# A change to a kernel

A Trainium2 kernel in raw Bass. Each change is traced through the code before it is run; then its result is given, and at the end why.

## The inputs

From the reference program:

~~~python
D_MODEL = 1024
BATCH = 1
SEQ = 512
DEPTH = 1
CHUNK = 64
SB_BLOCK = 128
SB_HEADS = 8
SB_HEAD_DIM = 64
SB_WIDTH = SB_HEADS * SB_HEAD_DIM
RET_HEADS = 8
RET_QK_DIM = 64
RET_V_DIM = 128
RET_QK_WIDTH = RET_HEADS * RET_QK_DIM
RET_V_WIDTH = RET_HEADS * RET_V_DIM
IN_COLS = 3 * SB_WIDTH + 2 * RET_QK_WIDTH + 2 * RET_V_WIDTH
N_BRANCHES = 2
ROPE_BASE = 10000.0
N_GROUPS = 4
EXPERTS_PER_GROUP = 4
N_EXPERTS = N_GROUPS * EXPERTS_PER_GROUP
TOP_K_IN_GROUP = 2
D_FF_EXPERT = 512
EPS = 1e-6
HEAD_DIM = 64
MIX_WIDTH = D_MODEL
N_HEADS_A = (MIX_WIDTH // 2) // HEAD_DIM
N_HEADS_B = (MIX_WIDTH // 2) // HEAD_DIM
D_NOPE = HEAD_DIM
D_ROPE = HEAD_DIM // 2
KV_RANK = 2 * HEAD_DIM
V_DIM = HEAD_DIM
IDX_HEADS = 8
IDX_DIM = HEAD_DIM
TOPK_MAX = 256
Q_BLOCK = 128
DILATED_PATTERNS = ((128, 1), (512, 4), (2048, 16))
CROSS_HEADS = 4
CROSS_HEAD_DIM = D_MODEL // CROSS_HEADS
MEM_TOKENS = 256
D_FF = 4 * D_MODEL
ROPE_THETA = 10000.0
NORM_EPS = 1e-6
_drawn_inputs = setup_inputs
def setup_inputs(seed=0):
    out = dict(first_inputs(seed))
    for name, value in second_inputs(seed + 1).items():
        if name != "x":
            out[name + "_2"] = value
    return out
def setup_inputs(seed=0):
    import zlib
    import numpy as np
    out = dict(_drawn_inputs(seed))
    spreads = {}
    factors = {'b_gate': 3.686,
     'ret_norm_g': 3.066,
     'b_group_router': 3.861,
     'b_expert_router': 4.508,
     'norm_mix_g_2': 3.004,
     'kv_norm_g_2': 8.0,
     'norm_cross_g_2': 8.0,
     'norm_mem_g_2': 8.0,
     'norm_mlp_g_2': 9.664,
     'norm_final_g_2': 7.425}
    for name, (base, spread) in spreads.items():
        noise = np.random.default_rng([zlib.crc32(name.encode()), seed]).standard_normal(out[name].shape)
        drawn = base * np.exp(spread * noise) if base else spread * noise
        out[name] = __import__('jax').numpy.asarray(drawn.astype(out[name].dtype))
    for name, factor in factors.items():
        out[name] = (out[name] * factor).astype(out[name].dtype)
    return out
~~~

## The kernel

This version passes the check below. Parts that the changes do not touch are left out, as marked.

~~~python
import numpy as np
import concourse.bass as bass
from concourse import mybir
F32 = mybir.dt.float32
FR = mybir.dt.float32r
I32 = mybir.dt.int32
U32 = mybir.dt.uint32
ACT = mybir.ActivationFunctionType
ALU = mybir.AluOpType
AX = mybir.AxisListType
P = 128
D = 1024
S = 512
KT = D // P
TB = S // P
HEADS = 8
HD = 64
RV = 128
NG, NE = 4, 16
NR = NG + NE
FF = 512
MEM = 256
# ... lines 23 to 34 left out
SEG = {512: 0, 384: 512, 128: 896, 256: 1024}
SPAN = 1280
COLS = {}
# ... lines 38 to 59 left out
def build(nc, d):
    BASE = 16512
    def at(name, kb, shape, dt=F32):
        return nc.alloc_sbuf_tensor_at(name, shape, dt, offset=BASE + int(kb * 1024))
    def sem(name):
        return nc.alloc_semaphore(name)
# ... lines 66 to 76 left out
    ones = at("ones", 129.5, [P, P])
    before = at("before", 130, [P, P])
# ... lines 79 to 83 left out
    def col(name, i=0):
        return cols[:, COLS[name] + i:COLS[name] + i + 1]
    psum = nc.alloc_psum_tensor("psum", [P, 8, 512], F32)
# ... lines 87 to 123 left out
    def dense_sync(sp, name, after=None):
# ... lines 125 to 132 left out
    def dense_pool(pool, name, after=None):
# ... lines 134 to 176 left out
        def __init__(self, done, first=0):
# ... lines 178 to 180 left out
    def dense_pe(pe, name, ah, al, n_tok=S, kts=KT, token_major=False, hooks=None,
                 norm=None):
        n, k = turns(name)
        c0, t0, per = FIRST_CHUNK[name], FIRST_TILE[name], per_chunk(name)
        def body(i):
            for b in range(k):
# ... lines 187 to 190 left out
                for m in range(per):
                    j = per * b + m
                    bank = (t0 + j) % 4
                    pe.wait_ge(bank_free, t0 + j + 1 + k * per * i)
                    for kt in range(kts):
                        if norm and j == 0:
                            norm.wait_split(pe, kt + 1)
# ... lines 198 to 201 left out
                        else:
                            mm = three_pass(pe, psum[:, bank, 0:n_tok], wh[:, m, kt, :], wl[:, m, kt, :],
                                            ah[:, kt, 0:n_tok], al[:, kt, 0:n_tok], kt == 0, kt == kts - 1)
# ... lines 205 to 207 left out
        if hooks:
            for i in range(n):
# ... lines 210 to 219 stand in the diff
            self.x, self.gain, self.n, self.hi, self.lo, self.out, self.bank = x, gain, n_tok, hi, lo, out, bank
            self.u, self.a, self.s = norms["sums"], norms["all"], KT * norms["split"]
            norms["sums"] += sums
            norms["all"] += not deferred
            norms["split"] += hi is not None
            w = n_tok * 4 / 1024
# ... lines 226 to 232 stand in the diff
                self.y = [at(f"{tag}_y{b}", y_kb + w * b, [P, n_tok]) for b in range(3)]
        def gain_of(self, kt):
            return col(self.gain, kt) if isinstance(self.gain, str) else self.gain[:, kt:kt + 1]
        def wait_scaled(self, eng, n):
            eng.wait_ge(n_scaled, KT * self.a + n)
        def wait_split(self, eng, n=KT):
            eng.wait_ge(n_low, self.s + n)
# ... lines 240 to 245 left out
        def act_sum(self, act, arrived, meanwhile=None, root=True):
            if root:
                self.warm_up(act)
            for kt in range(KT):
                arrived(act, kt)
                self.square(act, kt)
            if meanwhile:
                meanwhile()
# ... lines 254 to 279 stand in the diff
                a, b = self.sq
            else:
# ... lines 282 to 290 stand in the diff
            else:
                dve.wait_ge(n_inverted, self.u + 1)
            def low(kt):
                dve.wait_ge(n_high, self.s + kt + 1)
                dve.tensor_tensor(self.lo[:, kt, :], self.y[kt % 3][:, :], self.hi[:, kt, :].bitcast(F32),
                                  ALU.subtract).then_inc(n_low, 1)
            for kt in range(KT):
                if self.hi is not None and kt >= 3:
                    dve.wait_ge(n_low, self.s + kt - 2)
                y = self.y[kt % 3][:, :] if self.hi is not None else self.out[:, kt, :]
                dve.scalar_tensor_tensor(out=y, in0=self.x[:, kt, :], scalar=self.gain_of(kt), in1=self.rstd[:, :],
                                         op0=ALU.mult, op1=ALU.mult).then_inc(n_scaled, 1)
# ... lines 303 to 306 left out
        def high_gained(self, act, kt):
            act.activation(self.hi[:, kt, :], self.x[:, kt, :], ACT.Copy, scale=self.gain_of(kt)).then_inc(n_high, 1)
        def low_gained(self, dve, kt):
            dve.wait_ge(n_high, self.s + kt + 1)
            dve.scalar_tensor_tensor(out=self.lo[:, kt, :], in0=self.x[:, kt, :], scalar=self.gain_of(kt),
                                     in1=self.hi[:, kt, :].bitcast(F32), op0=ALU.mult, op1=ALU.subtract)\
               .then_inc(n_low, 1)
        def wait_inverted(self, eng):
            eng.wait_ge(n_inverted, self.u + 1)
        def pe(self, pe):
            pe.wait_ge(n_added, (KT - 1) * (self.u + 1))
            pe.matmul(psum[:, self.bank, 0:self.n], ones[:, :], self.sum[:, :], start=True, stop=True)\
              .then_inc(n_summed, 1)
    dve_step = sem("dve_step")
    steps = {"dve": 0}
    def link(dve, ins):
# ... lines 323 to 329 stand in the diff
            dve.wait_ge(tile_done, t0 + t + 1)
            dve.tensor_tensor(res[:, t, :], res[:, t, :], psum[:, (t0 + t) % 4, :], ALU.add).then_inc(bank_free, 1)
            if norm and t >= 1 and norm.hi is not None:
                norm.low_gained(dve, t - 1)
            if norm and t >= 2:
                norm.add_square(dve, t - 1)
        if norm:
# ... lines 337 to 344 stand in the diff
        for t in range(KT):
            if t % 2 == 1:
                split_hi(act, c0 + 2 + t // 2, t0 + t + 1)
            act.wait_ge(bank_free, t0 + t + 5)
            if gained:
                gained(t)
# ... lines 351 to 356 left out
    x_landed = [sem(f"x_landed{g}") for g in range(4)]
# ... lines 358 to 360 left out
    cols_landed = sem("cols_landed")
# ... lines 362 to 406 left out
    Z = [flat[:, 1536 * b:1536 * b + SPAN] for b in range(2)]
# ... lines 408 to 413 left out
    def sticks_tensor(pe):
        pe.wait_ge(bank_free, FIRST_TILE["gate_sb"] + 4)
        def scores(h):
            r = HD * (h % 2)
            if h >= 2:
                pe.wait_ge(w_done, h - 1)
            for j in range(TB):
                o, n = span(j)
                mm = pe.matmul(Z[h % 2][:, o:o + n], sb_k[r:r + HD, h // 2, j * P:(j + 1) * P],
                               sb_q[r:r + HD, h // 2, j * P:S], start=(j != 3), stop=True, skip_group_check=True)
            mm.then_inc(z_done, 1)
# ... lines 425 to 435 left out
        def values(h):
# ... lines 437 to 453 left out
    def sticks_vector(dve):
# ... lines 455 to 458 left out
        def low(p):
# ... lines 460 to 467 left out
    def sticks_scalar(act):
# ... lines 469 to 482 left out
        def high(p):
# ... lines 484 to 494 left out
    def sticks_gpsimd(pool):
        def mask(buf, done):
            for j in range(TB):
                o, _ = span(j)
                ins = pool.affine_select(out=buf[:, o:o + P], in_=buf[:, o:o + P], compare_op=ALU.is_gt, fill=0.0,
# ... lines 500 to 508 left out
    ret_q = at("ret_q", 144, [P, 4, S])
    ret_k = at("ret_k", 152, [P, 4, S])
# ... lines 511 to 575 left out
    def gate_scalar(act):
        dense_act(act, "gate_sb", lambda e, i, j, bank: e.activation(
            gate[:, bass.ds(4 * i + j, 1), :], psum[:, bank:bank + 1, :], ACT.Sigmoid,
            bias=cols[:, bass.ds(4 * i + j + COLS["bgate"], 1)]).then_inc(bank_free, 1))
# ... lines 580 to 584 left out
    def gate_vector(dve):
        def gated(e, i, j, bank):
            e.wait_ge(tile_done, FIRST_TILE["sb_out"] + j + 1)
            e.tensor_tensor(mix[:, j, :], psum[:, bank, :], gate[:, j, :], ALU.mult).then_inc(bank_free, 1)
        dve.wait_ge(bank_free, FIRST_TILE["sb_out"] + 4)
        dense_vector(dve, "sb_out", gated)
        rot1.vector(dve, "ret_q", 2)
        rot1.vector(dve, "ret_k", 2)
    def gate_tensor(pe):
        dense_pe(pe, "gate_sb", x_hi, x_lo)
        dense_pe(pe, "sb_out", y_hi, y_lo, kts=4, norm=Parts(y_low))
# ... lines 596 to 608 stand in the diff
        for h in range(2):
            sp.dma_start(dec[h][:, :], d["decay"][h]).then_inc(r_landed[h], 16)
    def retention_sync(sp):
        for h in range(2, HEADS):
            sp.wait_ge(rp_done, h - 1)
            sp.dma_start(dec[h % 2][:, :], d["decay"][h]).then_inc(r_landed[h % 2], 16)
# ... lines 615 to 687 stand in the diff
    g_mul, g_hi, g_lo, m_add, m_hi, m_lo = (
        sem("mix_" + n) for n in ("gated", "gated_high", "gated_low", "sum", "high", "low"))
    mem = at("mem", 176, [P, KT, MEM])
    mem_landed = sem("mem_landed")
    m_high = at("mem_hi", 96, [P, KT, MEM], FR)
    m_low = at("mem_lo", 104, [P, KT, MEM], FR)
    norm_mem = Norm("norm_mem", mem, "mem", 184, n_tok=MEM, hi=m_high, lo=m_low, bank=7, rstd_kb=140, y_kb=141)
    norm2 = Norm("norm2", res, "ffn", 184, deferred=True)
    hn = at("hn", 144, [P, KT, S])
    hn_ready = sem("hn_ready")
    names5 = ("ret_g", "gate_ret", "ret_out", "out")
    def mix_sync(sp):
        sp.wait_ge(rv_done, HEADS)
# ... lines 701 to 710 left out
    def mix_scalar(act):
        t0, c0 = FIRST_TILE["ret_g"], FIRST_CHUNK["ret_g"]
        norm_mem.act_sum(act, lambda e, kt: e.wait_ge(mem_landed, 16), root=False)
        def high(t):
# ... lines 715 to 727 left out
        dense_act(act, "gate_ret", lambda e, i, j, bank: e.activation(
            gate2[:, bass.ds(4 * i + j, 1), :], psum[:, bank:bank + 1, :], ACT.Sigmoid,
            bias=cols[:, bass.ds(4 * i + j + COLS["bgate"] + KT, 1)]).then_inc(bank_free, 1))
        norm_mem.act_root(act)
        t0, c0 = FIRST_TILE["ret_out"], FIRST_CHUNK["ret_out"]
        for t in range(KT):
            act.wait_ge(m_add, t + 1)
            act.activation(x_hi[:, t, :], mix[:, t, :], ACT.Copy).then_inc(m_hi, 1)
            if t % 2 == 1:
                split_hi(act, c0 + 2 + t // 2, t0 + t + 1)
        norm_mem.act_split(act)
        residual_act(act, "out", norm2, root=False, gained=lambda t: act.activation(
            hn[:, t, :], res[:, t, :], ACT.Copy, scale=col("ffn", t)).then_inc(hn_ready, 1))
# ... lines 741 to 747 stand in the diff
               .then_inc(g_lo, 1)
        for t in range(KT):
            dve.wait_ge(bank_free, t0 + t + 5)
            dve.tensor_tensor(g_tmp[t % 4][:, :], g_tmp[t % 4][:, :], ret_y[:, t, :], ALU.mult).then_inc(g_mul, 1)
# ... lines 752 to 758 stand in the diff
            dve.wait_ge(m_hi, t + 1)
            dve.tensor_tensor(x_lo[:, t, :], mix[:, t, :], x_hi[:, t, :].bitcast(F32), ALU.subtract).then_inc(m_lo, 1)
        for t in range(KT):
# ... lines 762 to 767 left out
            dve.tensor_tensor(mix[:, t, :], mix[:, t, :], m_tmp[t % 4][:, :], ALU.add).then_inc(m_add, 1)
            if t >= 1:
# ... lines 770 to 779 stand in the diff
        dense_pe(pe, "out", x_hi, x_lo, norm=Parts(m_lo))
    LISTS = NE * TB + 4
    hn_rows = nc.dram_tensor("hn_rows", [S, D], F32).ap()
    expert_rows = nc.dram_tensor("expert_rows", [2 * S + P, D], F32).ap()
# ... lines 784 to 789 left out
    hn_tok = [at(f"hn_tok{b}", 160 + 4 * b, [P, D]) for b in range(2)]
    w_router = at("w_router", 168, [P, KT, NR])
    _small = [170.0]
    def small(name, shape, dt=F32):
        t = at("r_" + name, _small[0], shape, dt)
        _small[0] += (int(np.prod(shape[1:])) * 4 + 31) // 32 * 32 / 1024
# ... lines 796 to 802 stand in the diff
        ("geq", [NG]), ("gord", [NG]), ("gtop", []), ("gone", [NG]), ("gpen", [NG])))
    ml, eeq, eord, etop = (small(n, [P, TB] + s) for n, s in (("masked", [NE]), ("eeq", [NE]), ("eord", [NE]), ("etop", [])))
    best = small("best", [P, 2, TB])
    eoh = small("eone", [P, 2, TB, NE])
    both = small("both", [P, TB, NE])
# ... lines 808 to 816 left out
    lgt_done, lgt_read = sem("route_logits_t"), sem("route_logits_t_read")
    r_in, lg_done, tr_done, tr_read, hn_stored, gdif_done, gexp_done, edif_done, eexp_done, both_done, rank_done, \
        hot_done, lists_done = (sem("route_" + n) for n in (
# ... lines 820 to 857 left out
    def route_tensor(pe):
# ... lines 859 to 865 left out
        def mean_squares():
            pe.wait_ge(n_added, (KT - 1) * (norm2.u + 1))
            for q in range(TB):
                mm = pe.matmul(psum[:, 6, 256 + q:257 + q], norm2.sum[:, q * P:(q + 1) * P], ones[:, 0:1],
                               start=(q == 0), stop=(q == TB - 1), skip_group_check=True)
# ... lines 871 to 877 stand in the diff
        def rows(q):
            for half in range(2):
# ... lines 880 to 909 left out
    def route_scalar(act):
        def rows(q):
            for half in range(2):
# ... lines 913 to 915 left out
                act.activation(hn_tok[q % 2][:, half * 512:(half + 1) * 512], psum[:, 4 + half, :], ACT.Copy,
                               scale=tok_rstd[:, q:q + 1]).then_inc(tr_read, 1)
            act.wait_ge(tr_read, 2 * (q + 1))
            act.dma_start(hn_rows[q * P:(q + 1) * P, :], hn_tok[q % 2][:, :])\
               .then_inc(hn_half[q] if q < 2 else hn_stored, 16)
# ... lines 921 to 928 stand in the diff
        dense_act(act, "k_mem", lambda e, i, j, bank: e.activation(
            kc_out[:, 4 * i + j, :], psum[:, bank, 0:MEM], ACT.Copy).then_inc(bank_free, 1),
            hooks={0: lambda: [rows(2), rows(3)]})
        act.wait_ge(gdif_done, 1)
        act.activation(gexp[:, :, :], gdif[:, :, :], ACT.Exp).then_inc(gexp_done, 1)
        act.wait_ge(edif_done, 1)
        act.activation(eexp[:, :], edif[:, :], ACT.Exp).then_inc(eexp_done, 1)
        dense_act(act, "v_mem", lambda e, i, j, bank: e.activation(
            vc_out[:, j % 2, 512 * i + 256 * (j // 2):512 * i + 256 * (j // 2) + 256], psum[:, bank, 0:256],
            ACT.Copy).then_inc(bank_free, 1), ahead=False)
        act.wait_ge(hn_stored, 32)
    def route_vector(dve):
        def first_best(values, top, eq, order, otop, one, nth, n):
            link(dve, dve.tensor_reduce(top, values, AX.X, ALU.max))
            link(dve, dve.tensor_tensor(eq[:, :, :], values, wide(top, [P, TB, n], 2), ALU.is_equal))
# ... lines 944 to 951 stand in the diff
        for q in range(TB):
            ins = dve.scalar_tensor_tensor(out=lg[:, q, :], in0=psum[:, 6, q * NR:(q + 1) * NR],
                                           scalar=tok_rstd[:, q:q + 1], in1=b_router[:, :], op0=ALU.mult, op1=ALU.add)
        link(dve, ins)
# ... lines 956 to 963 left out
        for q in range(TB):
            ins = dve.tensor_tensor(ml4[:, q], ml4[:, q], wide(gpen[:, q, :], [P, NG, 4], 2), ALU.add)
        link(dve, ins)
        first_best(ml[:, :, :], best[:, 0, :], eeq, eord, etop, eoh[:, 0], ranks[:, NG:NG + NE], NE)
        link(dve, dve.scalar_tensor_tensor(out=ml[:, :, :], in0=eoh[:, 0], scalar=-2 * BIG, in1=ml[:, :, :],
                                           op0=ALU.mult, op1=ALU.add))
# ... lines 970 to 975 left out
        for k in range(2):
            ins = dve.tensor_tensor(pick[:, k], psum[:, 6, 0:TB * NE].rearrange("p (q e) -> p q e", e=NE),
                                    eoh[:, k], ALU.mult)
        link(dve, ins)
        for k in range(2):
            ins = dve.tensor_reduce(rank[:, k, :], pick[:, k], AX.X, ALU.add)
# ... lines 982 to 987 left out
        link(dve, dve.scalar_tensor_tensor(out=slot[:, :, :], in0=w1[:, :, :], scalar=-float(P),
                                           in1=rank[:, :, :], op0=ALU.mult, op1=ALU.add))
# ... lines 990 to 994 left out
        for v in range(TB):
            ins = dve.tensor_tensor(list_hot[:, :, v, :], tagged[:, :, :, :].rearrange("p k q e -> p (k q) e"),
# ... lines 997 to 1077 left out
    y_stored = [sem(f"moe_y_stored{b}") for b in range(2)]
    tr = [sem(f"moe_x_transposed{b}") for b in range(2)]
    tr_high = sem("moe_x_high")
    tr_ev = [sem(f"moe_x_low{b}") for b in range(2)]
    moe_high, moe_low, moe_used, y_free, silu_done, h_ready, ht_done, ht_high, ht_read, yy_read, credits = (
        sem("moe_" + n) for n in ("high", "low", "used", "y_free", "silu", "hidden", "hidden_t", "hidden_t_high",
# ... lines 1084 to 1086 left out
    def expert_loop(eng, body):
        n_rounds = rounds_of(eng)
        with eng.Fori(0, n_rounds) as r:
            with eng.Fori(0, PAIRS) as i:
                body(r * PAIRS + i, i, r)
# ... lines 1092 to 1098 stand in the diff
        def _(sp):
            sp.wait_ge(kv_moved, 32)
# ... lines 1101 to 1303 left out
    yrow = [[at(f"yrow{k}{q}", 144 + 4 * (4 * k + q), [P, D]) for q in range(TB)] for k in range(2)]
    ysum = at("ysum", 176, [P, TB, D])
    yrows_landed = [sem(f"yrows_landed{q}") for q in range(TB)]
# ... lines 1307 to 1319 stand in the diff
        @block.sync
        def _(sp):
# ... lines 1322 to 1330 left out
        def _(dve):
# ... lines 1332 to 1349 left out
            add(7)
            dve.wait_ge(esum_sq, 2 * TB)
# ... lines 1352 to 1359 stand in the diff
                pool.wait_ge(yt_added, 2 * q + 2)
                if q >= 2:
                    pool.wait_ge(esq_done, 2 * (q - 1))
                pool.tensor_tensor(hg[q % 2][:, :, :], res[:, :, q * P:(q + 1) * P],
                                   wide(cols[:, COLS["end1"]:COLS["end1"] + KT], [P, KT, P], 2), ALU.mult)\
                    .then_inc(hg_done, 1)
# ... lines 1366 to 1368 left out
        def _(act):
            for q in range(TB):
                act.wait_ge(yt_added, 2 * q + 2)
                if q >= 1:
                    act.wait_ge(esum_sq, 2 * q - 1)
                act.activation(esq[0][:, :, :], res[:, :, q * P:(q + 1) * P], ACT.Square).then_inc(esq_done, 1)
                act.wait_ge(hg_done, q + 1)
                if q >= 1:
                    act.wait_ge(esum_sq, 2 * q)
                act.activation(esq[1][:, :, :], hg[q % 2][:, :, :], ACT.Square).then_inc(esq_done, 1)
                if q < RING:
# ... lines 1380 to 1387 stand in the diff
                for m in range(2):
                    pe.wait_ge(esq_done, 2 * q + m + 1)
                    for kt in range(KT):
                        mm = pe.matmul(psum[:, 5 + m, q * P:(q + 1) * P], ones[:, :], esq[m][:, kt, :],
                                       start=(kt == 0 and q == 0), stop=(kt == KT - 1), skip_group_check=True)
                    mm.then_inc(esum_sq, 1)
# ... lines 1394 to 1410 left out
    bias = at("kept_bias", 178, [P, SPAN])
# ... lines 1412 to 1415 left out
    top8 = at("top8", 207.25, [P, 8])
    q_i = at("q_idx", 80, [P, 4, S])
# ... lines 1418 to 1425 stand in the diff
    rot2 = Rotary("rot2", (96, 104), [("q_idx", 2, 8), ("q_rope", 1, 16), ("q_b", 2, 8), ("k_b", 2, 8)])
    kc_t = [at(f"keys_t{b}", 170 + 2 * b, [P, S]) for b in range(2)]
    proj_in, kv_steps, ct_done, ct_read, ql_done, \
        ql_read, li_done, li_relu, li_added, li_masked, x1_done, wi_read, wi_turned, wi_ready, k_rotated, k_moved = (
            sem("proj_" + n) for n in (
# ... lines 1431 to 1436 left out
    def project_sync(sp):
# ... lines 1438 to 1441 left out
        sp.dma_start(bias[:, o:o + P], d["causal"][:, o:o + P]).then_inc(proj_in, 16)
# ... lines 1443 to 1479 left out
    def project_scalar(act):
# ... lines 1481 to 1483 left out
        act.activation(kv_sq[:, :], psum[:, KEYS_T % 4, :], ACT.Square).then_inc(bank_free, 1)
        act.wait_ge(tile_done, KEYS_T + 2)
        act.activation(wi[96:96 + HEADS, :], psum[96:96 + HEADS, (KEYS_T + 1) % 4, :], ACT.Copy,
                       scale=HEADS ** -0.5 * HD ** -0.5).then_inc(wi_read, 1)
        split_hi(act, KEYS_C + 2, KEYS_T + 2)
# ... lines 1489 to 1495 stand in the diff
        def q_nope(e, i, j, bank):
            e.activation(q_a[0:HD, 2 * j, :], psum[0:HD, bank, :], ACT.Copy)
            e.activation(q_a[HD:P, 2 * j + 1, :], psum[HD:P, bank, :], ACT.Copy).then_inc(bank_free, 1)
# ... lines 1499 to 1506 left out
        act.activation(c_tok[:, :, :].rearrange("p q c -> p (q c)"), psum[:, 7, :], ACT.Copy).then_inc(ct_read, 1)
        for h in range(HEADS):
            r = HD * (h % 2)
            act.wait_ge(ql_done, h + 1)
            act.activation(k_a[r:r + HD, h, :], psum[r:r + HD, 4 + h % 4, :], ACT.Copy).then_inc(ql_read, 1)
        dense_act(act, "q_rope")
        act.wait_ge(k_moved, 32)
        for src, r, odd in ((k_both, HD, 0), (k_r, 0, 1)):
            for h in range(odd, HEADS, 2):
                ins = act.activation(k_a[r:r + 32, h, :], src[r:r + 32, :], ACT.Copy)
        ins.then_inc(ql_read, 1)
        for name in ("q_b", "k_b"):
            dense_act(act, name)
        dense_act(act, "v_b", lambda e, i, j, bank: e.activation(
            v_b[:, j % 4, 256 * (j // 4):256 * (j // 4) + 256], psum[:, bank, 0:256], ACT.Copy).then_inc(bank_free, 1))
    def project_vector(dve):
# ... lines 1523 to 1525 left out
        dve.wait_ge(tile_done, KEYS_T + 2)
        dve.wait_ge(wi_read, 1)
# ... lines 1528 to 1534 stand in the diff
        rot2.vector(dve, "q_idx", 2)
# ... lines 1536 to 1543 stand in the diff
        dve.wait_ge(wi_ready, 1)
        for u, (qt, h, o, n) in enumerate(INDEX):
            dve.wait_ge(li_relu, u + 1)
            if h == 0:
                dve.tensor_scalar(bias[:, o:o + n], relu[u % 2][:, 0:n], w_eff[:, qt, h:h + 1], None, ALU.mult)\
# ... lines 1549 to 1563 left out
        done = 0
        for upto, turn in turns8:
            for qt in rounds8[done:upto]:
                keep_eight(qt)
            done = upto
# ... lines 1569 to 1574 left out
    def project_tensor(pe):
# ... lines 1576 to 1589 left out
        pe.matmul(psum[:, 4, :], ones[:, :], kv_sq[:, :], start=True, stop=True).then_inc(kv_steps, 1)
        for q in range(TB):
            mm = pe.transpose(psum[:, 5, q * HEADS:(q + 1) * HEADS], wi[96:96 + HEADS, q * P:(q + 1) * P],
                              ident[96:96 + HEADS, 96:96 + HEADS])
        mm.then_inc(wi_turned, 1)
# ... lines 1595 to 1601 stand in the diff
            r = HD * (h % 2)
            if u >= 4:
# ... lines 1604 to 1608 left out
        pe.wait_ge(kv_steps, KV_NORMED)
# ... lines 1610 to 1640 left out
    def attend_tensor(pe):
        def scores(h):
            for qt in reversed(range(TB)):
                if h >= 2 and qt >= TB - 2:
                    pe.wait_ge(t_read, 2 * (h - 1) - (qt == TB - 1))
                n = P * (qt + 1)
                o = SEG[n]
                out, q = Z[h % 2][:, o:o + n], slice(qt * P, (qt + 1) * P)
                if h < HEADS:
                    lhs, rhs = q_a[:, h, q], k_a[:, h, 0:n]
                else:
                    r, g = HD * (h % 2), h % HEADS // 2
                    lhs, rhs = q_b[r:r + HD, g, q], k_b[r:r + HD, g, 0:n]
                mm = pe.matmul(out, lhs, rhs, start=(qt != 0), stop=True, skip_group_check=True)
            mm.then_inc(s_done, 1)
# ... lines 1656 to 1666 left out
        def values(h):
# ... lines 1668 to 1677 left out
            for j in range(TB):
# ... lines 1679 to 1682 left out
                mm = pe.matmul(out[:, S - n:S], lhs, prob_t[h % 2][:, o:o + n], start=(j == 0), stop=(j == TB - 1),
                               skip_group_check=True)
# ... lines 1685 to 1708 left out
    def attend_vector(dve):
        def low(p):
# ... lines 1711 to 1713 left out
        def softmax(h):
            b = h % 2
            scale = (HD + 32) ** -0.5 if h < HEADS else HD ** -0.5
# ... lines 1717 to 1723 left out
            for lo, hi, blocks in ((0, S, (3,)), (S, SPAN, (0, 1, 2))):
                link(dve, dve.tensor_tensor(score[b][:, lo:hi], Z[b][:, lo:hi], (bias if h < HEADS else dil_bias)[:, lo:hi],
                                            ALU.add))
                for qt in blocks:
                    n = P * (qt + 1)
                    ins = dve.tensor_reduce(smax[b][:, qt:qt + 1], score[b][:, SEG[n]:SEG[n] + n], AX.X, ALU.max)
# ... lines 1730 to 1732 left out
        def normalise(h):
# ... lines 1734 to 1737 left out
            for qt in range(2):
                n = P * (qt + 1)
                ins = dve.tensor_scalar(score[b][:, SEG[n]:SEG[n] + n], score[b][:, SEG[n]:SEG[n] + n],
# ... lines 1741 to 1752 left out
    def attend_scalar(act):
        def high(p):
            act.wait_ge(av_done, 2 * p + 2)
            act.activation(y_hi[:, p, :], psum[:, 7, :], ACT.Copy).then_inc(av_high, 1)
        def exp(h):
            b = h % 2
            scale = (HD + 32) ** -0.5 if h < HEADS else HD ** -0.5
            act.wait_ge(s_read, 2 * h + 1)
            for qt in reversed(range(TB)):
# ... lines 1762 to 1764 left out
                ins = act.activation(score[b][:, SEG[n]:SEG[n] + n], score[b][:, SEG[n]:SEG[n] + n], ACT.Exp,
                                     bias=snmax[b][:, qt:qt + 1], scale=scale, accum_out=ssum[b][:, qt:qt + 1])
# ... lines 1767 to 1827 left out
    def cross_stage_scalar(act):
        residual_act(act, "out2", norm_cross, root=False, gained=lambda t: norm_cross.high_gained(act, t))
        dense_act(act, "q_cross", hooks={0: lambda: norm_cross.act_root(act)})
        def exp(h):
            act.wait_ge(cs_max, h + 1)
            for q in range(TB):
                ins = act.activation(cs[h % 2][:, q, :], flat[:, 1024 * (h % 2) + 256 * q:1024 * (h % 2) + 256 * (q + 1)],
# ... lines 1835 to 1843 left out
        def high(t):
# ... lines 1845 to 1854 left out
    def cross_stage_vector(dve):
        def scaled(e, i, j, bank):
# ... lines 1857 to 1874 left out
        def low(t):
# ... lines 1876 to 1889 left out
    def cross_stage_tensor(pe):
# ... lines 1891 to 1894 left out
        def scores(h):
            b = h % 2
            if h >= 2:
                pe.wait_ge(cs_exp, h - 1)
            for q in range(TB):
                for half in range(2):
                    mm = pe.matmul(flat[:, 1024 * b + 256 * q:1024 * b + 256 * (q + 1)],
                                   qc[:, 2 * h + half, q * P:(q + 1) * P], kc[:, 2 * h + half, :],
                                   start=(half == 0 and q % 2 == 0), stop=(half == 1), skip_group_check=True)
            mm.then_inc(cs_done, 1)
# ... lines 1905 to 1912 left out
        def values(h):
# ... lines 1914 to 1966 left out
    def mlp_vector(dve):
        def low(g, t):
# ... lines 1969 to 2047 left out
def _layout(v):
# ... lines 2049 to 2115 left out
    small = np.concatenate([a["w_group_router"][0], a["w_expert_router"][0]], axis=1)
# ... lines 2117 to 2150 left out
~~~

## The check

Each version is built for the chip and then run in the instruction-level simulator with its race detector on. The run must end, and the outputs must be finite and agree with the reference within bounds. A version can fail by a data race, a semaphore race, a deadlock, NaN or inf, wrong values, a read of memory that it has not written, or a refusal by the build. The simulator fills memory that was never written with NaN and refuses most reads of bytes that still belong to an earlier tile.

## Change 1, to the kernel above

~~~diff
--- before.py
+++ after.py
@@ -210,10 +210,13 @@
                 body(i)
         else:
             loop(pe, n, body)
-    warm = at("warm", 207.5, [P, 1])
-    n_squared, n_added, n_summed, n_rooted, n_inverted, n_scaled, n_high, n_low = (
-        sem("norm_" + x) for x in ("squared", "added", "summed", "rooted", "inverted", "scaled", "high", "low"))
+    n_squared, n_added, n_summed, n_logged, n_inverted, n_scaled, n_high, n_low = (
+        sem("norm_" + x) for x in ("squared", "added", "summed", "logged", "inverted", "scaled", "high", "low"))
     norms = {"sums": 0, "all": 0, "split": 0}
+    def inverse_root(act, out, log, mean, scale, logged, n, done):
+        act.activation(log, mean, ACT.Ln, scale=scale, bias=col("eps")).then_inc(logged, 1)
+        act.wait_ge(logged, n + 1)
+        act.activation(out, log, ACT.Exp, scale=-0.5).then_inc(done, 1)
     class Norm:
         def __init__(self, tag, x, gain, temps_kb, n_tok=S, hi=None, lo=None, out=None, bank=0,
                      rstd_kb=None, y_kb=None, sums=True, deferred=False):
@@ -226,7 +229,7 @@
             if sums:
                 self.sq = [at(f"{tag}_sq{b}", temps_kb + w * b, [P, n_tok]) for b in range(2)]
                 self.sum = at(f"{tag}_sum", temps_kb + 2 * w, [P, n_tok])
-                self.rms = at(f"{tag}_rms", temps_kb + 3 * w, [P, n_tok])
+                self.log = at(f"{tag}_log", temps_kb + 3 * w, [P, n_tok])
                 self.rstd = at(f"{tag}_rstd", temps_kb + 4 * w if rstd_kb is None else rstd_kb, [P, n_tok])
             if hi is not None and not deferred:
                 y_kb = temps_kb + 5 * w if y_kb is None else y_kb
@@ -254,26 +257,24 @@
             if root:
                 self.act_root(act)
         def warm_up(self, act):
-            act.activation(warm[:, :], col("eps"), ACT.Sqrt)
+            act.preload_act_table_set("natural_log_exp_and_others")
         def square(self, act, kt):
             if kt >= 2:
                 act.wait_ge(n_added, (KT - 1) * self.u + kt - 1)
             act.activation(self.sq[kt % 2][:, :], self.x[:, kt, :], ACT.Square).then_inc(n_squared, 1)
         def act_root(self, act):
             act.wait_ge(n_summed, self.u + 1)
-            act.activation(self.rms[:, :], psum[:, self.bank, 0:self.n], ACT.Sqrt, scale=1.0 / D, bias=col("eps"))\
-               .then_inc(n_rooted, 1)
+            inverse_root(act, self.rstd[:, :], self.log[:, :], psum[:, self.bank, 0:self.n], 1.0 / D, n_logged, self.u,
+                         n_inverted)
         def act_split(self, act):
             if self.hi is not None:
                 for kt in range(KT):
                     act.wait_ge(n_scaled, KT * self.a + kt + 1)
                     act.activation(self.hi[:, kt, :], self.y[kt % 3][:, :], ACT.Copy).then_inc(n_high, 1)
-        def vector_sum(self, dve, arrived, invert=True):
+        def vector_sum(self, dve, arrived):
             arrived(dve, KT - 1)
             for kt in range(1, KT):
                 self.add_square(dve, kt)
-            if invert:
-                self.vector_invert(dve)
         def add_square(self, dve, kt):
             dve.wait_ge(n_squared, KT * self.u + kt + 1)
             if kt == 1:
@@ -282,9 +283,6 @@
                 a, b = self.sum, self.sq[kt % 2]
                 dve.wait_ge(n_added, (KT - 1) * self.u + kt - 1)
             dve.tensor_tensor(self.sum[:, :], a[:, :], b[:, :], ALU.add).then_inc(n_added, 1)
-        def vector_invert(self, dve):
-            dve.wait_ge(n_rooted, self.u + 1)
-            dve.reciprocal(self.rstd[:, :], self.rms[:, :]).then_inc(n_inverted, 1)
         def vector_split(self, dve, ready=None):
             if ready:
                 ready()
@@ -323,7 +321,7 @@
         steps["dve"] += 1
         ins.then_inc(dve_step, 1)
         dve.wait_ge(dve_step, steps["dve"])
-    def add_residual(dve, name, norm=None, invert=True):
+    def add_residual(dve, name, norm=None):
         t0 = FIRST_TILE[name]
         dve.wait_ge(bank_free, t0 + 4)
         for t in range(KT):
@@ -337,8 +335,6 @@
             if norm.hi is not None:
                 norm.low_gained(dve, KT - 1)
             norm.add_square(dve, KT - 1)
-            if invert:
-                norm.vector_invert(dve)
     def residual_act(act, name, norm, root=True, gained=None):
         c0, t0 = FIRST_CHUNK[name], FIRST_TILE[name]
         norm.warm_up(act)
@@ -596,13 +592,14 @@
         dense_pe(pe, "ret_q", x_hi, x_lo)
         dense_pe(pe, "ret_k", x_hi, x_lo)
         dense_pe(pe, "ret_v", x_hi, x_lo, token_major=True)
-    prod = [at(f"ret_prod{b}", 176 + 5 * b, [P, SPAN]) for b in range(2)]
+    prod = [at(f"ret_prod{b}", kb, [P, SPAN]) for b, kb in enumerate((176, 181, 104, 139))]
     dec = [at(f"decay{b}", 186 + 2 * b, [P, S]) for b in range(2)]
     ret_y = at("ret_y", 80, [P, KT, S])
-    rq = [[at(f"ret_{n}{b}", 96 + 2 * k + 8 * b, [P, S]) for b in range(2)] for k, n in enumerate(("sq", "rms", "rstd"))]
+    ret_sq, ret_rstd = ([at(f"ret_{n}{b}", 96 + 2 * k + 4 * b, [P, S]) for b in range(2)]
+                        for k, n in enumerate(("sq", "rstd")))
     r_landed = [sem(f"decay_landed{b}") for b in range(2)]
-    rs_done, rp_done, rv_done, rc_done, rsq_done, rm_done, rr_done, ri_done, ry_done = (
-        sem("ret_" + n) for n in ("scores", "decayed", "values", "copied", "squared", "summed", "rooted", "inverted",
+    rs_done, rp_done, rv_done, rc_done, rsq_done, rm_done, rl_done, ri_done, ry_done = (
+        sem("ret_" + n) for n in ("scores", "decayed", "values", "copied", "squared", "summed", "logged", "inverted",
                                   "normed"))
     def retention_first_decays(sp):
         sp.wait_ge(y_done, HEADS)
@@ -615,73 +612,75 @@
     def retention_tensor(pe):
         rot1.wait(pe, "ret_k", 1)
         pe.wait_ge(bank_free, FIRST_TILE["ret_g"] + 4)
-        def scores(h):
-            r = HD * (h % 2)
-            if h >= 2:
-                pe.wait_ge(rp_done, h - 1)
+        def scores(p):
+            if p >= 1:
+                pe.wait_ge(rp_done, 2 * p)
             for j in range(TB):
                 o, n = span(j)
-                mm = pe.matmul(Z[h % 2][:, o:o + n], ret_k[r:r + HD, h // 2, j * P:(j + 1) * P],
-                               ret_q[r:r + HD, h // 2, j * P:S], start=(j != 3), stop=True, skip_group_check=True)
+                for h in (2 * p, 2 * p + 1):
+                    r = HD * (h % 2)
+                    mm = pe.matmul(Z[h % 2][:, o:o + n], ret_k[r:r + HD, p, j * P:(j + 1) * P],
+                                   ret_q[r:r + HD, p, j * P:S], start=(j != 3), stop=True, skip_group_check=True)
             mm.then_inc(rs_done, 1)
         def values(h):
             pe.wait_ge(rp_done, h + 1)
             if h >= 2:
-                pe.wait_ge(rr_done, h - 1)
+                pe.wait_ge(rl_done, h - 1)
             for j in range(TB):
                 o, n = span(j)
                 mm = pe.matmul(psum[:, 6 + h % 2, S - n:S], ret_v[:, j, h * RV:(h + 1) * RV],
-                               prod[h % 2][:, o:o + n], start=(j == 0), stop=(j == TB - 1), skip_group_check=True)
+                               prod[h % 4][:, o:o + n], start=(j == 0), stop=(j == TB - 1), skip_group_check=True)
             mm.then_inc(rv_done, 1)
         def mean_square(h):
             pe.wait_ge(rsq_done, h + 1)
-            pe.matmul(psum[:, 6 + h % 2, :], ones[:, :], rq[0][h % 2][:, :], start=True, stop=True)\
+            pe.matmul(psum[:, 6 + h % 2, :], ones[:, :], ret_sq[h % 2][:, :], start=True, stop=True)\
               .then_inc(rm_done, 1)
         scores(0)
         for h in range(HEADS):
-            if h + 1 < HEADS:
-                scores(h + 1)
+            if h % 2 == 0 and h + 2 < HEADS:
+                scores(h // 2 + 1)
             values(h)
             if h >= 1:
                 mean_square(h - 1)
         mean_square(HEADS - 1)
     def retention_vector(dve):
         def decayed(h):
-            dve.wait_ge(rs_done, h + 1)
+            dve.wait_ge(rs_done, h // 2 + 1)
             dve.wait_ge(r_landed[h % 2], 16 * (h // 2 + 1))
-            if h >= 2:
-                dve.wait_ge(rv_done, h - 1)
+            if h >= 4:
+                dve.wait_ge(rv_done, h - 3)
             for j in range(TB):
                 o, n = span(j)
-                ins = dve.tensor_tensor(prod[h % 2][:, o:o + n], Z[h % 2][:, o:o + n], dec[h % 2][:, 0:n], ALU.mult)
+                ins = dve.tensor_tensor(prod[h % 4][:, o:o + n], Z[h % 2][:, o:o + n], dec[h % 2][:, 0:n], ALU.mult)
             ins.then_inc(rp_done, 1)
         def norm(h):
-            dve.wait_ge(rr_done, h + 1)
-            dve.reciprocal(rq[2][h % 2][:, :], rq[1][h % 2][:, :]).then_inc(ri_done, 1)
             dve.wait_ge(ri_done, h + 1)
             dve.scalar_tensor_tensor(out=ret_y[:, h, :], in0=ret_y[:, h, :], scalar=col("ret", h),
-                                     in1=rq[2][h % 2][:, :], op0=ALU.mult, op1=ALU.mult).then_inc(ry_done, 1)
+                                     in1=ret_rstd[h % 2][:, :], op0=ALU.mult, op1=ALU.mult).then_inc(ry_done, 1)
+        decayed(0)
+        decayed(1)
         for h in range(HEADS):
-            decayed(h)
-            if h >= 2:
-                norm(h - 2)
-        norm(HEADS - 2)
+            if h + 2 < HEADS:
+                decayed(h + 2)
+            if h >= 1:
+                norm(h - 1)
         norm(HEADS - 1)
     def retention_scalar(act):
+        act.preload_act_table_set("natural_log_exp_and_others")
         for h in range(HEADS + 1):
             if h < HEADS:
                 act.wait_ge(rv_done, h + 1)
                 act.activation(ret_y[:, h, :], psum[:, 6 + h % 2, :], ACT.Copy).then_inc(rc_done, 1)
                 if h >= 2:
                     act.wait_ge(rm_done, h - 1)
-                act.activation(rq[0][h % 2][:, :], psum[:, 6 + h % 2, :], ACT.Square).then_inc(rsq_done, 1)
+                act.activation(ret_sq[h % 2][:, :], psum[:, 6 + h % 2, :], ACT.Square).then_inc(rsq_done, 1)
             if h >= 1:
                 g = h - 1
                 act.wait_ge(rm_done, g + 1)
                 if g >= 2:
-                    act.wait_ge(ri_done, g - 1)
-                act.activation(rq[1][g % 2][:, :], psum[:, 6 + g % 2, :], ACT.Sqrt, scale=1.0 / RV, bias=col("eps"))\
-                   .then_inc(rr_done, 1)
+                    act.wait_ge(ry_done, g - 1)
+                inverse_root(act, ret_rstd[g % 2][:, :], ret_rstd[g % 2][:, :], psum[:, 6 + g % 2, :], 1.0 / RV, rl_done, g,
+                             ri_done)
     g_tmp = [at(f"g_tmp{b}", 144 + 2 * b, [P, S]) for b in range(4)]
     gate2 = at("gate2", 160, [P, KT, S])
     m_tmp = [at(f"m_tmp{b}", 152 + 2 * b, [P, S]) for b in range(4)]
@@ -741,7 +740,7 @@
     def mix_vector(dve):
         dve.wait_ge(ry_done, HEADS)
         t0 = FIRST_TILE["ret_g"]
-        norm_mem.vector_sum(dve, lambda e, kt: None, invert=False)
+        norm_mem.vector_sum(dve, lambda e, kt: None)
         def gated_low(t):
             dve.wait_ge(g_hi, t + 1)
             dve.tensor_tensor(y_lo[:, t, :], g_tmp[t % 4][:, :], y_hi[:, t, :].bitcast(F32), ALU.subtract)\
@@ -752,7 +751,6 @@
             if t >= 1:
                 gated_low(t - 1)
         gated_low(KT - 1)
-        norm_mem.vector_invert(dve)
         t0 = FIRST_TILE["ret_out"]
         dve.wait_ge(bank_free, t0 + 4)
         def mix_low(t):
@@ -770,10 +768,10 @@
                 mix_low(t - 1)
         mix_low(KT - 1)
         norm_mem.vector_split(dve)
-        add_residual(dve, "out", norm2, invert=False)
+        add_residual(dve, "out", norm2)
     def mix_tensor(pe):
         dense_pe(pe, "ret_g", x_hi, x_lo)
-        pe.wait_ge(rr_done, HEADS)
+        pe.wait_ge(rl_done, HEADS)
         norm_mem.pe(pe)
         dense_pe(pe, "gate_ret", x_hi, x_lo)
         dense_pe(pe, "ret_out", y_hi, y_lo, norm=Parts(g_lo))
@@ -796,7 +794,7 @@
         return t
     b_router, ranks, firsts, dest = (small(n, [P, w]) for n, w in (("bias", NR), ("ranks", NR), ("firsts", P + TB),
                                                                    ("dest", 2 * TB)))
-    tok_rms, tok_rstd = small("rms", [P, TB]), small("rstd", [P, TB])
+    tok_log, tok_rstd = small("log", [P, TB]), small("rstd", [P, TB])
     lg, gmax, gdif, gexp, gsum, pg = (small(n, [P, TB] + s) for n, s in (
         ("logits", [NR]), ("gmax", []), ("gdif", [NG]), ("gexp", [NG]), ("gsum", []), ("pgroup", [])))
     geq, gord, gtop, goh, gpen = (small(n, [P, TB] + s) for n, s in (
@@ -871,7 +869,7 @@
             mm.then_inc(n_summed, 1)
         def logits_by_token():
             pe.wait_ge(lgt_read, 1)
-            pe.wait_ge(n_rooted, norm2.u + 1)
+            pe.wait_ge(n_logged, norm2.u + 1)
             for q in range(TB):
                 mm = pe.transpose(psum[:, 6, q * NR:(q + 1) * NR], lg_t[0:NR, q * P:(q + 1) * P], ident[0:NR, 0:NR])
             mm.then_inc(lg_done, 1)
@@ -921,8 +919,7 @@
         act.wait_ge(lgt_done, 1)
         act.activation(lg_t[0:NR, :], psum[0:NR, 7, :], ACT.Copy).then_inc(lgt_read, 1)
         act.wait_ge(n_summed, norm2.u + 1)
-        act.activation(tok_rms[:, :], psum[:, 6, 256:256 + TB], ACT.Sqrt, scale=1.0 / D, bias=col("eps"))\
-           .then_inc(n_rooted, 1)
+        inverse_root(act, tok_rstd[:, :], tok_log[:, :], psum[:, 6, 256:256 + TB], 1.0 / D, n_logged, norm2.u, n_inverted)
         norm2.wait_inverted(act)
         rows(0)
         rows(1)
@@ -944,8 +941,6 @@
             link(dve, dve.tensor_tensor(order[:, :, :], eq[:, :, :], wide(nth, [P, TB, n], 1), ALU.mult))
             link(dve, dve.tensor_reduce(otop[:, :], order[:, :, :], AX.X, ALU.max))
             link(dve, dve.tensor_tensor(one, order[:, :, :], wide(otop[:, :], [P, TB, n], 2), ALU.is_equal))
-        dve.wait_ge(n_rooted, norm2.u + 1)
-        dve.reciprocal(tok_rstd[:, :], tok_rms[:, :]).then_inc(n_inverted, 1)
         norm2.wait_inverted(dve)
         dve.wait_ge(lg_done, 1)
         dve.wait_ge(r_in, 96)
@@ -1092,7 +1087,7 @@
         return n_rounds
     nc.clear_and_free_semaphores([
         z_done, log1p_steps, l_done, lm_done, c_done, w_done, wm_done, y_done, y_high, y_low,
-        rs_done, rp_done, rv_done, rc_done, rsq_done, rm_done, rr_done, ri_done, ry_done,
+        rs_done, rp_done, rv_done, rc_done, rsq_done, rm_done, rl_done, ri_done, ry_done,
         g_mul, g_hi, g_lo, m_add, m_hi, m_lo, *r_landed, *x_landed])
     with nc.Block() as block:
         @block.sync
@@ -1307,13 +1302,13 @@
     ys1, ys2, yt_done, yt_added = (sem("moe_sum_" + n) for n in ("first", "both", "transposed", "added"))
     hg = [at(f"h_gained{b}", 192 + 4 * b, [P, KT, P]) for b in range(2)]
     esq = [at(f"end_sq{b}", 48 + 4 * b, [P, KT, P]) for b in range(2)]
-    r12_inv, esum = (at(f"end_{n}", 56 + 2 * i, [P, S]) for i, n in enumerate(("rms12", "mean")))
-    erms = at("end_rms1", 204, [P, S])
+    log12, esum = (at(f"end_{n}", 56 + 2 * i, [P, S]) for i, n in enumerate(("log12", "mean")))
+    log1 = at("end_log1", 204, [P, S])
     r1 = at("end_rstd1", 140, [P, S])
     r12 = at("end_rstd12", 142, [P, S])
     g12 = at("end_gain12", 206, [P, KT])
-    hg_done, esq_done, esum_sq, esum_done, eroot = (
-        sem("end_" + n) for n in ("gained", "squared", "squares_summed", "mean", "rooted"))
+    hg_done, esq_done, esum_sq, esum_done, elog, einverted = (
+        sem("end_" + n) for n in ("gained", "squared", "squares_summed", "mean", "logged", "inverted"))
     norm3 = Norm("norm3", res, g12, 154, hi=x_hi, lo=x_lo, y_kb=164, sums=False)
     norm3.rstd = r12
     with nc.Block() as block:
@@ -1352,8 +1347,6 @@
             link(dve, dve.tensor_scalar(esum[:, :], psum[:, 5, :], EPS / D, EPS * EPS, ALU.mult, ALU.add))
             dve.scalar_tensor_tensor(out=esum[:, :], in0=psum[:, 6, :], scalar=1.0 / D, in1=esum[:, :],
                                      op0=ALU.mult, op1=ALU.add).then_inc(esum_done, 1)
-            dve.wait_ge(eroot, 1)
-            link(dve, dve.reciprocal(r12[:, :], r12_inv[:, :]))
         @block.gpsimd
         def _(pool):
             for q in range(TB):
@@ -1380,8 +1373,10 @@
                     split_hi(act, FIRST_CHUNK["keys"] + q, FIRST_TILE["keys"])
             norm3.warm_up(act)
             act.wait_ge(esum_done, 1)
-            act.activation(r12_inv[:, :], esum[:, :], ACT.Sqrt).then_inc(eroot, 1)
-            act.activation(erms[:, :], psum[:, 5, :], ACT.Sqrt, scale=1.0 / D, bias=col("eps")).then_inc(eroot, 1)
+            act.activation(log12[:, :], esum[:, :], ACT.Ln).then_inc(elog, 1)
+            act.wait_ge(elog, 1)
+            act.activation(r12[:, :], log12[:, :], ACT.Exp, scale=-0.5).then_inc(einverted, 1)
+            inverse_root(act, r1[:, :], log1[:, :], psum[:, 5, :], 1.0 / D, elog, 1, einverted)
         @block.tensor
         def _(pe):
             def sums(q):
@@ -1418,8 +1413,8 @@
     k_i = at("k_idx", 88, [P, S])
     w_uk = at("w_uk", 92, [P, HEADS, HD])
     relu = [at(f"relu{b}", 140 + 2 * b, [P, S]) for b in range(2)]
-    KV_SUMMED, KV_ROOTED, KV_INVERTED, KV_NORMED = 1, 2, 3, 4
-    kv_sq, kv_rms, kv_rstd = (at(f"kv_{n}", 183 + 2 * i, [P, S]) for i, n in enumerate(("sq", "rms", "rstd")))
+    KV_SUMMED, KV_LOGGED, KV_INVERTED, KV_NORMED = 1, 2, 3, 4
+    kv_sq, kv_log, kv_rstd = (at(f"kv_{n}", 183 + 2 * i, [P, S]) for i, n in enumerate(("sq", "log", "rstd")))
     k_both = at("k_both", 189, [P, S])
     wi = at("wi", 197, [P, S])
     cos_k, sin_k = at("cos_k", 199, [P, S]), at("sin_k", 201, [P, S])
@@ -1489,7 +1484,7 @@
         split_hi(act, KEYS_C + 3, KEYS_T + 3)
         dense_act(act, "q_idx")
         act.wait_ge(kv_steps, KV_SUMMED)
-        act.activation(kv_rms[:, :], psum[:, 4, :], ACT.Sqrt, scale=1.0 / P, bias=col("eps")).then_inc(kv_steps, 1)
+        inverse_root(act, kv_rstd[:, :], kv_log[:, :], psum[:, 4, :], 1.0 / P, kv_steps, KV_LOGGED - 1, kv_steps)
         act.wait_ge(wi_turned, 1)
         act.activation(w_eff[:, :, :].rearrange("p q h -> p (q h)"), psum[:, 5, 0:TB * HEADS], ACT.Copy)\
            .then_inc(wi_ready, 1)
@@ -1528,7 +1523,6 @@
         dve.tensor_tensor(kc_t[0][:, :], psum[:, (KEYS_T + 1) % 4, :], cos_k[:, :], ALU.mult).then_inc(bank_free, 1)
         dve.wait_ge(tile_done, KEYS_T + 3)
         dve.tensor_tensor(kc_t[1][:, :], psum[:, (KEYS_T + 2) % 4, :], sin_k[:, :], ALU.mult).then_inc(bank_free, 1)
-        link(dve, dve.reciprocal(r1[:, :], erms[:, :]))
         for kt in range(KT // 2):
             dve.scalar_tensor_tensor(out=res[:, kt, :], in0=res[:, kt, :], scalar=col("end1", kt), in1=r1[:, :],
                                      op0=ALU.mult, op1=ALU.mult).then_inc(x1_done, 1)
@@ -1536,8 +1530,6 @@
         for kt in range(KT // 2, KT):
             dve.scalar_tensor_tensor(out=res[:, kt, :], in0=res[:, kt, :], scalar=col("end1", kt), in1=r1[:, :],
                                      op0=ALU.mult, op1=ALU.mult).then_inc(x1_done, 1)
-        dve.wait_ge(kv_steps, KV_ROOTED)
-        dve.reciprocal(kv_rstd[:, :], kv_rms[:, :]).then_inc(kv_steps, 1)
         dve.wait_ge(kv_steps, KV_INVERTED)
         dve.scalar_tensor_tensor(out=c_kv[:, :], in0=c_kv[:, :], scalar=col("kv"), in1=kv_rstd[:, :],
                                  op0=ALU.mult, op1=ALU.mult).then_inc(kv_steps, 1)
@@ -1595,7 +1587,7 @@
         dense_pe(pe, "q_nope", x_hi, x_lo)
         rot2.wait(pe, "q_idx", 1)
         pe.wait_ge(k_moved, 32)
-        pe.wait_ge(kv_steps, KV_ROOTED)
+        pe.wait_ge(kv_steps, KV_LOGGED)
         pe.wait_ge(wi_ready, 1)
         pe.wait_ge(x1_done, KT)
         for u, (qt, h, o, n) in enumerate(INDEX):
~~~

### Trace

1. The hunks, in order.
- Norm setup: `warm` goes, `n_rooted` becomes `n_logged`, and `inverse_root` (Ln, wait, Exp with scale -0.5) is added.
- Norm class: `rms` becomes `log` at the same offset, `warm_up` preloads a table set, and `act_root` writes `rstd` and increments `n_inverted`. `vector_invert` and the `invert` arguments go.
- Retention buffers: `prod` grows from 2 to 4 (176, 181, 104, 139 KiB). `ret_sq` is at 96/100 and `ret_rstd` at 98/102. `rr_done` becomes `rl_done`.
- Retention bodies: scores go in head pairs, decays run two heads ahead, the reciprocal goes, and ACT waits on `ry_done`.
- Mix: the DVE invert goes and the PE waits on `rl_done`.
- Route: `tok_log`, with the inverse on ACT.
- End block: `log12`, `log1`, `elog`, `einverted`; `r12` and `r1` are written by ACT.
- Projection: `kv_log`, `KV_LOGGED`; the reciprocals for `r1` and `kv_rstd` go.

2. `inverse_root` arithmetic: exp(-0.5·ln(scale·m + eps)) is the reciprocal root. The inputs are positive, since eps is added or, for `esum`, EPS*EPS and scaled squares are. Ln and Exp share the named set, by the Trainium skill's "ScalarE: Activation LUTs". Sigmoid in `gate_ret` sits between preload and use; the same page says a load is placed before every activation that needs one. Exp's error of up to about 165 ULP is near 1e-5 relative, on a common factor per token. The Ln output is below about 14 in size, so its rounding adds about 1e-6. No sizeable error follows.

3. Ln to Exp on ACT is a same-engine read after write. Is it ordered? `.then_inc(logged, 1)` followed by `act.wait_ge(logged, n + 1)` orders it. For norm u, `n_logged` holds u before, and the wait is for u+1. Only ACT increments it, so the wait has one meaning. `n_inverted` is then incremented once per summed norm, as before, and readers wait for `self.u + 1`. In `ret_rstd` output equals input, element by element, after the wait.

4. Norm users. `norm_mem.act_root` comes after `gate_ret`, and needs `n_summed`, from `norm_mem.pe`, which needs seven adds by DVE in `vector_sum`, done before the gated loop. DVE reads `rstd` in `vector_split` behind `dve.wait_ge(n_inverted, self.u + 1)`. The address 140 KiB is inside `prod[3]` (139 to 144). The last read of `prod[3]` is `values(7)`, and `rl_done` 8 follows it before `norm_mem.pe`, hence before this Exp. The `y` buffers at 141 to 144 come later still.

5. Pair scores. Head 2p uses rows 0 to 63 and `Z[0]`, flat 0 to 1279, banks 0 to 2; head 2p+1 uses rows 64 to 127 and `Z[1]`, flat 1536 to 2815, banks 3 to 5. Different row tiles in one bank would collide, by the PSUM page of the Trainium skill; here their banks differ. In each Z, j=1 starts bank 1 (or 4) and j=3 follows at offset 896 with `start=False`, so the clear bits make it overwrite. Interleaving the other head touches no bit of that bank. One increment on the last matmul covers both heads, since matmuls complete in program order.

6. Reuse of Z. `scores(1)` waits `rp_done` 2, `scores(2)` waits 4, `scores(3)` waits 6: both Z buffers have been read each time. `decayed(h)` waits `rs_done` h//2+1: 1,1,2,2,3,3,4,4. The counts agree.

7. Reuse of `prod`. `decayed(4)` writes slot 0 behind `rv_done` 1, which `values(0)` gives; `decayed(7)` writes slot 3 behind `rv_done` 4, from `values(3)`. `values(h)` waits `rp_done` h+1 and reads slot h%4. The decay tables: the load for h waits `rp_done` h-1, so the head h-2 read is over.

8. Does the new order lock? PE: S0, S1, V0, V1, M0, S2, V2, M1, V3, M2, S3, V4, M3, V5, M4, V6, M5, V7, M6, M7. DVE: D0, D1, D2, D3, N0, D4, N1, D5, N2, D6, N3, D7, N4 to N7. S2 needs D3, which needs only S1. N0 needs M0, before S2. D4 needs S2 and V0. S3 needs D5, behind N1, which needs M1, before S3. D6 needs S3 and V2. D7 stands behind N3, which needs M3, which needs only V4 and its square before it. V7 needs D7. No cycle appears on PE and DVE.

9. ACT in the same run. For h=1: copy and square of head 1, then Ln for g=0 after `rm_done` 1. V2 overwrites bank 6 only after `rl_done` 1, when Ln has read it. The h=2 square of `ret_sq[0]` waits `rm_done` 1. For g=2, `act.wait_ge(ry_done, 1)` means N0 has read `ret_rstd[0]`; N0 stands before D4 and depends on nothing later from ACT. For g=7 the wait is `ry_done` 6, from N5, needing only `ri_done` 6. It closes. `mean_square` overwrites the value bank after `rsq_done`, the square being behind the copy on the strict FIFO.

10. Addresses. `ret_y` is 80 to 96, `ret_sq`/`ret_rstd` fill 96 to 104, `prod[2]` 104 to 109, `prod[3]` 139 to 144, `ret_q` starts at 144. None of these overlap. The old temporaries covered 96 to 102 and 104 to 110, so 102 to 104 and 139 to 144 are newly live here. Of the new range, 140 to 144 serves `norm_mem` next, so only 139 to 140 has no printed owner. The lines that place other constants there are left out. Earlier users on the PE are over, because `decayed` waits `rs_done`, behind `ret_v`.

11. Mix and route. `pe.wait_ge(rl_done, HEADS)` guards bank 7 until the last Ln has read it. In route, the PE waits `n_logged` before writing bank 6, so Ln has read columns 256 to 259. ACT's `rows` and DVE's logits both stand behind `wait_inverted`. `tok_log` keeps the size of `tok_rms`.

12. End block: `elog` goes 1, wait 1, then Ln to 2 with wait n+1 = 2. `einverted` is incremented twice and no wait on it exists, since unchanged lines cannot name it. Are reads of `r12` and `r1` unordered? The DVE body of this block ends at the `esum_done` line, so no later read is there. `r1` is read in `project_vector` after `dve.wait_ge(wi_read, 1)`, and ACT's increment of `wi_read` comes after the Exp on that FIFO queue.

13. `r12` is read through `norm3.rstd`, in lines left out, after this block. The boundary must order it. `kept_bias` at 178 is loaded over `ysum` (176 to 192) with no printed wait, and `kv_sq` at 183 likewise, so the design rests on block ends as barriers. The Trainium skill does not say what a block end does. Nothing printed shows a read inside the block, so no race is shown. PSUM 5 is read by ACT after DVE, behind `esum_done`.

14. Later overwrites: `relu` at 140 and 142 covers `r1` and `r12`. The index stage on PE waits `x1_done` KT, so `r1` has been read. The printed order of the `r12` readers is not altered by the diff.

15. KV: `KV_SUMMED` 1, Ln makes 2 and ACT waits 2, Exp makes 3, and DVE waits `KV_INVERTED` 3 and makes 4. Each step depends on the one before, so no wait can be met by another increment. PE waits 2, after Ln has read bank 4.

16. Weighing: pair scores, four-slot `prod` and all renamed counts close. The riskiest new access is the unawaited `r12` written by ACT; it is closed by the end of the DVE body right after `esum_done`, which puts its readers beyond the block. The 139 KiB slot is the remaining unknown, along with the support for the preload call. The forecast is a pass.

Verdict before the run: it passes the check (chance of passing: 80 in 100).

### Result

The version passed the check.

## Why change 1 passed

A near version failed with a data race:

~~~text
PsumBankConflict: PSUM bank conflict (core 0): PE WRITE(psum) and the earlier Activation READ(psum) both use PSUM bank 6, partitions 0-31, and nothing orders them: the earlier instruction is Activation instruction #118 and engine PE is only synchronized with Activation instructions through #117.
Prior Instruction I-1217 : ACT Activation out=[dt.float32@ret_y_104_set:[[4096, 128], [1, 512]]] in=[dt.float32@psum_set+3072:[[4096, 128], [1, 512]], 0, 1, 0] func=ActivationFunctionType.Copy  update:S[ret_copied]++1
[cut]
~~~

From that version to this one:

~~~diff
--- before.py
+++ after.py
@@ -671,8 +671,8 @@
             if h < HEADS:
                 act.wait_ge(rv_done, h + 1)
+                act.activation(ret_y[:, h, :], psum[:, 6 + h % 2, :], ACT.Copy).then_inc(rc_done, 1)
                 if h >= 2:
                     act.wait_ge(rm_done, h - 1)
                 act.activation(ret_sq[h % 2][:, :], psum[:, 6 + h % 2, :], ACT.Square).then_inc(rsq_done, 1)
-                act.activation(ret_y[:, h, :], psum[:, 6 + h % 2, :], ACT.Copy).then_inc(rc_done, 1)
             if h >= 1:
                 g = h - 1
~~~

The place most easily broken is the hand-over of banks 6 and 7 from ACT back to PE. `values(h)` leaves the head's output in `psum[:, 6 + h % 2, :]`. ACT reads it twice, with a Copy into `ret_y` and a Square into `ret_sq`, and `mean_square(h)` then overwrites the whole bank with `start=True`. PE's only wait there is `pe.wait_ge(rsq_done, h + 1)`; no printed PE line waits on `rc_done`.

The Copy is safe because it stands before the Square that increments `rsq_done`. The PSUM page of the Trainium skill calls ScalarE's queue strict FIFO.

The near version puts the Copy after the Square. Its message names a Copy with `update:S[ret_copied]++1`, reading `psum_set+3072`, which is 6 × 512, so bank 6. The output carries no offset, so this is head 0. The Copy is Activation instruction #118 and PE is synchronized only through #117, likely head 0's Square. The message says only that PE writes bank 6, and the record of that instruction is cut; it is likely `mean_square(0)`. The rule comes from the message and the code: a wait on an activation's increment covers ACT's activations up to the one that increments, not the one behind it.

On a chip (not run) the Copy could read sums of squares or raise `PSUM_COLLISION`.

The trace in hindsight. Step 9 decided it: "the square being behind the copy on the strict FIFO" is the order that the near version reverses. Recounted: the PE and DVE orders of step 8, the `rs_done` sequence 1,1,2,2,3,3,4,4, `rv_done` 1 and 4 for `decayed(4)` and `decayed(7)`, banks 0 to 2 and 3 to 5, and the old spans 96 to 102 and 104 to 110 all hold.

Step 16 ranked `r12` as riskiest and did not name the bank hand-over. Steps 10 and 13 rested on left-out lines, and step 2's sizes were estimates. The pass settles, for the checker, the 139 KiB slot, the preload call, the readers of `r12` past the block end, and the accuracy of Ln and Exp.

To carry over. When ACT reads one PSUM bank twice before PE overwrites it and PE's only wait there is on an activation's increment, check that this increment sits on the last of those reads in ACT's queue or on a later activation, especially where a change reorders or rewrites either read.
